# A change to a kernel

A Trainium2 kernel in Tile. Each change is traced through the code before it is run; then its result is given, and at the end why.

## The inputs

From the reference program:

~~~python
D_MODEL = 1024
BATCH = 1
SEQ = 512
DEPTH = 1
POOL_WINDOWS = (2, 4, 8, 16)
POOL_GROUPS = 4
POOL_W = D_MODEL // 2
POOL_GC = POOL_W // POOL_GROUPS
HEAD_DIM = 64
B_HEADS = 8
B_W = B_HEADS * HEAD_DIM
IDX_HEADS = 8
IDX_DIM = 32
DSA_TOPK = 256
C_HEADS = 8
C_KV_GROUPS = 2
C_W = C_HEADS * HEAD_DIM
KVW = C_KV_GROUPS * HEAD_DIM
CMP_LEN = 32
CMP_STRIDE = 16
SLC_LEN = 64
SLC_N = 16
WIN = 512
FORCE_BONUS = 1e4
N_BRANCH = 3
QBLK = 128
LN_EPS = 1e-5
NEG = -1e30
ALPHA = (2 * DEPTH) ** 0.25
BETA = (8 * DEPTH) ** -0.25
IN_WIDTHS = (POOL_W, POOL_W,
             B_W, HEAD_DIM, HEAD_DIM, B_W,
             IDX_HEADS * IDX_DIM, IDX_DIM, IDX_HEADS,
             C_W, KVW, KVW, KVW, KVW, KVW, KVW,
             C_HEADS * 3, C_W,
             N_BRANCH * D_MODEL)
N_IN = sum(IN_WIDTHS)
kernel_name = "hybrid_pool_dsa_nsa_deepnorm"
_drawn_inputs = setup_inputs
def setup_inputs(seed: int = 0) -> dict:
    key = jax.random.key(seed)
    ks = jax.random.split(key, 19)
    nrm = lambda k, shape, s: jax.random.normal(k, shape, jnp.float32) * s
    L, D = DEPTH, D_MODEL
    return {
        "x": nrm(ks[0], (BATCH, SEQ, D), 1.0),
        "w_in": nrm(ks[1], (L, D, N_IN), D ** -0.5),
        "b_in": nrm(ks[2], (L, N_IN), 0.02),
        "pool_w": nrm(ks[3], (L, POOL_GROUPS, POOL_GC, POOL_GC), POOL_GC ** -0.5),
        "pool_b": nrm(ks[4], (L, POOL_GROUPS, POOL_GC), 0.02),
        "pool_scale": 1.0 + nrm(ks[5], (L, POOL_W), 0.02),
        "cmp_pos_k": nrm(ks[6], (L, CMP_LEN, HEAD_DIM), 0.1),
        "cmp_pos_v": nrm(ks[7], (L, CMP_LEN, HEAD_DIM), 0.1),
        "cmp_w1_k": nrm(ks[8], (L, CMP_LEN * HEAD_DIM, HEAD_DIM), (CMP_LEN * HEAD_DIM) ** -0.5),
        "cmp_w2_k": nrm(ks[9], (L, HEAD_DIM, HEAD_DIM), HEAD_DIM ** -0.5),
        "cmp_w1_v": nrm(ks[10], (L, CMP_LEN * HEAD_DIM, HEAD_DIM), (CMP_LEN * HEAD_DIM) ** -0.5),
        "cmp_w2_v": nrm(ks[11], (L, HEAD_DIM, HEAD_DIM), HEAD_DIM ** -0.5),
        "w_proj_a": nrm(ks[12], (L, POOL_W, D), POOL_W ** -0.5 * BETA),
        "w_proj_b": nrm(ks[13], (L, B_W, D), B_W ** -0.5 * BETA),
        "w_proj_c": nrm(ks[14], (L, C_W, D), C_W ** -0.5 * BETA),
        "w_o": nrm(ks[15], (L, D, D), D ** -0.5 * BETA),
        "ln_g": 1.0 + nrm(ks[16], (L, D), 0.02),
        "ln_b": nrm(ks[17], (L, D), 0.02),
    }
def setup_inputs(seed=0):
    import zlib
    import numpy as np
    out = dict(_drawn_inputs(seed))
    spreads = {}
    factors = {'b_in': 8.0,
     'pool_b': 8.0,
     'pool_scale': 8.0,
     'cmp_pos_k': 8.0,
     'cmp_pos_v': 8.0,
     'cmp_w1_k': 8.0,
     'cmp_w2_k': 8.0,
     'cmp_w1_v': 4.354,
     'cmp_w2_v': 4.023,
     'w_proj_b': 3.043,
     'w_proj_c': 2.923,
     'ln_g': 2.86,
     'ln_b': 2.874}
    for name, (base, spread) in spreads.items():
        noise = np.random.default_rng([zlib.crc32(name.encode()), seed]).standard_normal(out[name].shape)
        drawn = base * np.exp(spread * noise) if base else spread * noise
        out[name] = __import__('jax').numpy.asarray(drawn.astype(out[name].dtype))
    for name, factor in factors.items():
        out[name] = (out[name] * factor).astype(out[name].dtype)
    return out
~~~

## The kernel

This version passes the check below. Parts that the changes do not touch are left out, as marked.

~~~python
from contextlib import ExitStack
import concourse.bass as bass
import concourse.tile as tile
from concourse import mybir
from concourse._compat import with_exitstack
F32 = mybir.dt.float32
F32R = mybir.dt.float32r
BF = mybir.dt.bfloat16
F16 = mybir.dt.float16
AF = mybir.ActivationFunctionType
OP = mybir.AluOpType
AX = mybir.AxisListType
PSUM = bass.MemoryType.PSUM
S = 512
D = 1024
NT = S // 128
KT = D // 128
NEG = -1e30
MARK = -3e38
PSC = 2.0 ** 14
ALPHA = 2.0 ** 0.25
NV = 352
I_IQ, I_KK, I_CQ, I_KC, I_VC, I_CZ, I_BQ, I_BZ, I_AX, I_AZ, I_G = (
    1, 3, 5, 9, 10, 11, 15, 19, 23, 27, 31)
NTILES = I_G + 24
EARLY = (0, I_KK)
@with_exitstack
def trunk(ctx, tc, a, out, dbg=None):
    nc = tc.nc
    dbg = dbg or (lambda *_: None)
    cp = ctx.enter_context(tc.tile_pool(name="cp", bufs=1))
    bp = ctx.enter_context(tc.tile_pool(name="bp", bufs=1))
    sp = ctx.enter_context(tc.tile_pool(name="sp", bufs=2))
    pd = ctx.enter_context(tc.tile_pool(name="pd", bufs=2, space=PSUM))
    pm = ctx.enter_context(tc.tile_pool(name="pm", bufs=1, space=PSUM))
    pq = ctx.enter_context(tc.tile_pool(name="pq", bufs=3, space=PSUM))
    pv = ctx.enter_context(tc.tile_pool(name="pv", bufs=2, space=PSUM))
    BUFS = {"x": 8, "wst": 2, "wh": 2, "wl": 2, "s": 3, "p": 2, "pt": 2, "q": 4, "k": 5, "z": 2, "y": 8, "b": 6}
    def big(tag, name, dt=F32, shape=(128, 2, 512)):
        return bp.tile(list(shape), dt, tag=tag, name=name, bufs=BUFS[tag])
# ... lines 41 to 44 left out
    def qps(name):
        return pq.tile([128, 512], F32, tag="pq", name=name)
    def mps(name):
        return pm.tile([128, 512], F32, tag="pm", name=name)
    def f(ap):
        return ap.bitcast(F32)
    def split(h, l, src):
        nc.scalar.activation(h, src, AF.Copy)
        nc.vector.tensor_sub(l, src, f(h))
    def mm3(ps, wh, wl, rh, rl, start, stop):
        nc.tensor.matmul(ps, wh, rh, start=start, stop=False)
        nc.tensor.matmul(ps, wh, rl, start=False, stop=False)
        nc.tensor.matmul(ps, wl, rh, start=False, stop=stop)
    def const(name):
        t = cp.tile(list(a[name].shape), F32, name=name)
        nc.sync.dma_start(t, a[name])
        return t
    POOL = [False]
    def load_w(src, n, tag="w"):
        st = big("wst", f"{tag}_st", F32, (128, 1024))
        h = big("wh", f"{tag}_h", F32R, (128, 1024))
        l = big("wl", f"{tag}_l", F32R, (128, 1024))
        with tc.high_priority():
            nc.sync.dma_start(st[:, :n], src)
            nc.scalar.activation(h[:, :n], st[:, :n], AF.Copy)
            eng = nc.gpsimd if POOL[0] else nc.vector
            eng.tensor_sub(l[:, :n], st[:, :n], f(h[:, :n]))
# ... lines 72 to 75 left out
    def load_x(k):
        st = big("b", "xst", F32, (128, 512))
        nc.sync.dma_start(st, a["xT"][:, k, :])
        split(xh[k // 2][:, k % 2, :], xl[k // 2][:, k % 2, :], st)
    def load_early(i, c, n):
        if c == 0:
            early[i] = [big(t, f"w{i}{t}", d, (128, 1024)) for t, d in (("wst", F32), ("wh", F32R), ("wl", F32R))]
        s = slice(c * 1024 // n, (c + 1) * 1024 // n)
        st, h, l = early[i]
        nc.sync.dma_start(st[:, s], a["wt"][i][:, s])
        split(h[:, s], l[:, s], st[:, s])
    with tc.high_priority():
        for k in range(KT):
            load_x(k)
            if k < 4:
                load_early(EARLY[k // 2], k % 2, 2)
    def X(part, k, s0=0, s1=S):
        return (xh, xl)[part][k // 2][:, k % 2, s0:s1]
    bias = const("bias")
    bhalf = cp.tile([128, NTILES], F32, name="bhalf")
    nc.vector.tensor_scalar(bhalf, bias, 0.5, None, op0=OP.mult)
    def dense(i, m=128, s0=0):
        wh, wl = early[i][1:] if i in early else load_w(a["wt"][i], 1024, f"w{i}")
        ps = dps(f"d{i}")
        n = S - s0
# ... lines 101 to 106 stand in the diff
    def lo(dst, src, b, h):
        nc.vector.scalar_tensor_tensor(dst, src, b, f(h), op0=OP.add, op1=OP.subtract)
    LOW, UPP = slice(0, 64), slice(64, 128)
    def keystack(name, ps, b, r):
        o = LOW if r == UPP else UPP
        kk = big("k", name, F32R)
        hi(kk[r, 0], ps[r], b[r])
        hi(kk[o, 0], ps[r], b[r])
        lo(kk[r, 1], ps[r], b[r], kk[r, 0])
# ... lines 116 to 125 stand in the diff
            lo(q[o, hh], ps[r], b[r], q[r, hh])
        return q
    VH = cp.tile([128, NT, 320], F16, name="vh")
    VL = cp.tile([128, NT, 320], F16, name="vl")
    IW = cp.tile([128, NT, 8], F32, name="iw")
    GS = cp.tile([128, NT, 24], F32, name="gs")
    vscale = cp.tile([128, 1], F32, name="vscale")
    yscale = cp.tile([128, 1], F32, name="yscale")
    ident = cp.tile([128, 128], F32, name="ident")
    def values():
        nc.sync.dma_start(ident, a["ident"])
        bve = big("b", "bve", F32, (128, NV))
        nc.sync.dma_start(bve, bass.AP(tensor=a["bve"].tensor, offset=a["bve"].offset, ap=[[0, 128], [1, NV]]))
        wv = []
# ... lines 140 to 160 stand in the diff
        e2 = sm("ve2", 1, 1)
        nc.vector.tensor_reduce(e2, vm, AX.X, OP.max)
        nc.vector.tensor_scalar(e2, e2, 2.0 ** -100, None, op0=OP.max)
        eb = sp.tile([128, 1], mybir.dt.uint32, name="eb", bufs=1)
        nc.vector.tensor_scalar(eb, e2.bitcast(mybir.dt.uint32), 0x7F800000, None, op0=OP.bitwise_and)
        nc.vector.reciprocal(vscale, eb.bitcast(F32))
        nc.vector.tensor_scalar(vscale, vscale, 2.0 ** 13, None, op0=OP.mult)
        nc.vector.tensor_scalar(yscale, eb.bitcast(F32), 2.0 ** -14 / PSC, None, op0=OP.mult)
        for i in range(2):
            t, v = slice(2 * i, 2 * i + 2), vv[i]
            nc.scalar.activation(VH[:, t], v[:, :, :320], AF.Copy, scale=vscale)
            nc.vector.scalar_tensor_tensor(VL[:, t], v[:, :, :320], vscale, VH[:, t], op0=OP.mult, op1=OP.subtract)
            nc.vector.tensor_scalar(IW[:, t], v[:, :, 320:328], 8 ** -0.5 * 32 ** -0.5, None, op0=OP.mult)
            nc.scalar.activation(GS[:, t], v[:, :, 328:352], AF.Tanh, scale=0.5)
        nc.vector.tensor_scalar(GS, GS, 1.0, PSC * 0.5, op0=OP.add, op1=OP.mult)
# ... lines 176 to 189 stand in the diff
            q = q2[:, hh % 2, :384]
            r = [slice(32 * (hh ^ z), 32 * (hh ^ z) + 32) for z in range(4)]
            l, o = (r[2], r[3]) if hh % 2 == 0 else (r[3], r[2])
            nc.gpsimd.memset(f(q[o]), 0.0)
            hi(q[r[0]], ps[r[0]], b[r[0]])
            if hh % 2:
                hi(q[r[1]], ps[r[0]], b[r[0]])
            else:
                nc.vector.tensor_scalar(q[r[1]], ps[r[0]], b[r[0]], None, op0=OP.add)
            lo(q[l], ps[r[0]], b[r[0]], q[r[0]])
            QI.append(q)
    def index_scores(j):
        n = (j + 1) * 128
        acc = cp.tile([128, n], F32, name=f"acc{j}")
        for h in range(8):
            ps = qps(f"is{j}{h}")[:, :n]
            nc.tensor.matmul(ps, QI[h][:, (j - 1) * 128:j * 128], KI[:, :n], start=True, stop=True)
            rel = big("b", "rel", F32, (128, 512))[:, :n]
            nc.scalar.activation(rel, ps, AF.Relu)
            if h == 0:
# ... lines 210 to 215 stand in the diff
        negm[j] = acc
    def topk_round(j):
        m8 = sm("m8", 8, 6)
        nc.vector.max(m8, negm[j])
        nc.vector.match_replace(negm[j], m8, negm[j], MARK)
    def topk_end(j):
        nc.vector.tensor_scalar(negm[j], negm[j], MARK, NEG, op0=OP.not_equal, op1=OP.mult)
        dbg(f"negm{j}", negm[j])
# ... lines 224 to 240 stand in the diff
            for hf in range(2):
                nc.vector.scalar_tensor_tensor(
                    bk[64 * hf:64 * hf + 64, g],
                    ps[r, 16 * hf:16 * hf + 496].rearrange("p (n l) -> p n l", l=16), b[r],
                    pos[r, None, 16 * hf:16 * hf + 16].to_broadcast([64, 31, 16]),
                    op0=OP.add, op1=OP.add)
# ... lines 247 to 255 stand in the diff
        nc.vector.memset(z, 0.0)
        for g in range(2):
            c = slice(31 * g, 31 * g + 31)
            nc.vector.scalar_tensor_tensor(z[:, g, :, :31], th[:, None, c].to_broadcast([64, 4, 31]), 1.0,
                                           ps[:, None, c].to_broadcast([64, 4, 31]), op0=OP.add, op1=OP.mult)
# ... lines 261 to 283 stand in the diff
            if p < 2:
                nc.vector.tensor_sub(v32, v32, v1)
# ... lines 286 to 303 stand in the diff
                h = u * nh + i
                ps = qps("qk" + nm)[:, :n]
# ... lines 306 to 312 stand in the diff
                nc.scalar.activation(s[:, i], s[:, i], AF.Exp, scale=0.125, bias=nb[:, i:i + 1],
                                     accum_out=den[:, i:i + 1])
            r = sm("r", 4)
            nc.vector.reciprocal(r[:, :nh], den[:, :nh])
            if gate is None:
                nc.vector.tensor_scalar(r[:, :nh], r[:, :nh], PSC, None, op0=OP.mult)
            else:
                nc.vector.tensor_mul(r[:, :nh], r[:, :nh], gate[:, u * nh:(u + 1) * nh])
# ... lines 321 to 344 stand in the diff
                nc.tensor.matmul(ps[:, j, h, :], q, KCL[:, g, :], start=False, stop=True)
        s = big("b", "cs", F32, (128, 4, 4, 32))
        for j in range(NT):
            nc.vector.tensor_add(s[:, j], ps[:, j], mcmp[:, j, None, :].to_broadcast([128, 4, 32]))
        sv = s.rearrange("p j h n -> p (j h) n")
        mx, den, r = sm("cmx", 16, 1), sm("cden", 16, 1), sm("cr", 16, 1)
        nc.vector.tensor_reduce(mx, sv, AX.X, OP.max)
        nc.vector.tensor_sub(sv, sv, mx[:, :, None].to_broadcast([128, 16, 32]))
        nc.scalar.activation(sv, sv, AF.Exp, scale=0.125)
        nc.vector.tensor_reduce(den, sv, AX.X, OP.add)
        nc.vector.reciprocal(r, den)
        rv = r.rearrange("p (j h) -> p j h", h=4)
        nc.vector.tensor_mul(rv, rv, GS[:, :, 12 * g:12 * g + 12:3])
        nc.vector.tensor_scalar(rv[:, 0], rv[:, 0], rowv, None, op0=OP.mult)
        nc.vector.tensor_mul(sv, sv, r[:, :, None].to_broadcast([128, 16, 32]))
        p = big("b", "cpp", F16, (128, 2, 512))
        s2 = s.rearrange("p j h n -> p (j h n)")
        nc.scalar.activation(p[:, 0], s2, AF.Copy)
        nc.vector.tensor_sub(p[:, 1], s2, p[:, 0])
        pt = sp.tile([128, 8, 128], F16, name="cpt", bufs=1)
        nc.sync.dma_start_transpose(pt, p.rearrange("p z n -> p (z n)"))
        return pt
    def cmp_av(acc, j, g, pt):
        for e in range(2):
            for z, vp in ((0, 0), (0, 1), (0, 2), (1, 0), (1, 1)):
                nc.tensor.matmul(acc[:, e, :], VC[vp][:, g, 2 * e:2 * e + 2, :].rearrange("p a d -> p (a d)"),
                                 pt[:, 4 * z + j, :], start=False, stop=False, skip_group_check=True)
    def finish(acc, j, Z, y):
        c = slice(j * 128, j * 128 + 128)
        nc.vector.scalar_tensor_tensor(y[:, :, c], acc, yscale, Z[:, :, c], op0=OP.mult, op1=OP.mult)
    def psum_acc(name):
        return pv.tile([128, 2, 128], F32, tag="pv", name=name)
    YA = []
    PL = {}
# ... lines 379 to 392 stand in the diff
        for i in range(g + 1):
            nxt = big("b", "xs", F32, (128, 512))
            sft = 1 << i
            nc.gpsimd.tensor_add(nxt[:, sft:], cur[:, sft:], cur[:, :S - sft])
            nc.gpsimd.tensor_copy(nxt[:, :sft], cur[:, :sft])
            cur = nxt
        e = sm("pe", 16, 1)
        nc.vector.tensor_mul(e[:, :w - 1], cur[:, :w - 1], PL["rcnt"][:, :w - 1])
        nc.vector.tensor_sub(e[:, :w - 1], e[:, :w - 1], x0[:, :w - 1])
        nc.vector.scalar_tensor_tensor(x0, cur, 1.0 / w, x0, op0=OP.mult, op1=OP.subtract)
        nc.vector.tensor_copy(x0[:, :w - 1], e[:, :w - 1])
# ... lines 404 to 410 stand in the diff
        ph, pl = big("b", "ph", F32R, (128, 512)), big("b", "pl", F32R, (128, 512))
# ... lines 412 to 427 stand in the diff
    def branch_d(d, br, Y, t, dst):
        wh, wl = load_w(a["wp"][br, d], 512, f"wp{br}")
        ps = dps("pp")
        for e in range(4):
# ... lines 432 to 530 stand in the diff
        YS[br] = []
        for g in range(2):
            h, l = big(t, f"yh{br}{g}", F32R), big(t, f"yl{br}{g}", F32R)
            split(h, l, src[g])
            YS[br].append((h, l))
# ... lines 536 to 545 stand in the diff
    lng, lnb = big("y", "lng", F32, (128, 1024)), big("y", "lnb", F32, (128, 1024))
    for t_, nme in ((lng, "ln_g"), (lnb, "ln_b")):
        nc.sync.dma_start(t_, bass.AP(tensor=a[nme].tensor, offset=a[nme].offset, ap=[[0, 128], [1, D]]))
    Zt = [big(t, f"z{i}", F32, (128, 1024)) for i, t in enumerate("szzy")]
    for t in range(NT):
        nc.sync.dma_start(Zt[t], a["x"][t * 128:(t + 1) * 128, :])
        nc.gpsimd.tensor_scalar(Zt[t], Zt[t], ALPHA, 1.0, op0=OP.mult, op1=OP.mult)
# ... lines 553 to 560 stand in the diff
            WO.append((h, l))
        for t in range(NT):
            ps = dps("wo")
            c = slice(t * 128, (t + 1) * 128)
            for k in range(KT):
                wh, wl = WO[k // 2]
                mm3(ps, MH[k // 4][:, k % 4, c], ML[k // 2][:, k % 2, c], wh[:, k % 2], wl[:, k % 2],
                    k == 0, k == KT - 1)
            z = Zt[t][:, hf * 512:(hf + 1) * 512]
            nc.vector.scalar_tensor_tensor(z, ps, 0.5, z, op0=OP.mult, op1=OP.add)
            if hf == 0:
                continue
            z = Zt[t]
            st = sm("bst", 12)
            for q in range(2):
                nc.vector.bn_stats(st[:, 6 * q:6 * q + 6], z[:, 512 * q:512 * q + 512])
            mv, ve, y, e = sm("mv", 2), sm("ve", 1), sm("rs", 1), sm("nw", 1)
            nc.vector.bn_aggr(mv, st)
            nc.vector.tensor_scalar(ve, mv[:, 1:2], 1e-5, None, op0=OP.add)
            nc.scalar.activation(y, ve, AF.Sqrt)
            nc.vector.reciprocal(y, y)
            nc.vector.tensor_mul(e, y, y)
            nc.vector.tensor_mul(e, e, ve)
            nc.vector.tensor_scalar(e, e, -0.5, 1.5, op0=OP.mult, op1=OP.add)
            nc.vector.tensor_mul(y, y, e)
            for q in range(2):
                c = slice(512 * q, 512 * q + 512)
                nc.vector.scalar_tensor_tensor(z[:, c], z[:, c], mv[:, 0:1], lng[:, c], op0=OP.subtract, op1=OP.mult)
            for q in range(2):
                c = slice(512 * q, 512 * q + 512)
                nc.vector.scalar_tensor_tensor(z[:, c], z[:, c], y, lnb[:, c], op0=OP.mult, op1=OP.add)
                nc.sync.dma_start(out[t * 128:(t + 1) * 128, c], z[:, c])
def layout(v):
    import numpy as np
    v = {k: np.asarray(x) for k, x in v.items()}
# ... lines 596 to 603 left out
    tiles = [np.concatenate([col["b_k"], col["i_k"], col["i_k"]])]
    tiles += np.split(col["i_q"], 2)
    for g in range(2):
        tiles.append(np.concatenate([col[n][64 * g:64 * g + 64] for n in ("c_ks", "c_kw")]))
    for n in ("c_q", "c_kc", "c_vc", "c_z", "b_q", "b_z", "a_x", "a_z"):
        tiles += np.split(col[n], len(col[n]) // 128)
    for d in range(8):
        tiles += [col["g"][1024 * br + 128 * d:1024 * br + 128 * d + 128] for br in range(3)]
    ix = np.stack(tiles)
    vi = np.concatenate([col[n] for n in ("b_v", "c_vs", "c_vw", "i_w", "c_g")])
    c = np.ascontiguousarray
    r = {
        "x": x,
        "xT": c(x.T.reshape(8, 128, S).transpose(1, 0, 2)),
        "wt": c(w.reshape(8, 128, -1)[:, :, ix].transpose(2, 1, 0, 3).reshape(NTILES, 128, 1024)),
        "bias": c(b[ix].T),
        "wve": c(w[:, vi].reshape(8, 128, NV).transpose(1, 0, 2)),
        "bve": c(b[vi]),
# ... lines 622 to 637 left out
    r["cmask"] = np.concatenate([np.zeros((128, 384), f4), np.where(t[None] <= t[:, None], 0, NEG).astype(f4)], 1)
# ... lines 639 to 645 left out
    return {k: c(x) for k, x in r.items()}
def kernel(**inputs):
    import concourse.bacc as _bacc
    from concourse.bass_utils import run_bass_kernel_spmd as _run
    nc = _bacc.Bacc("TRN2", target_bir_lowering=False, num_devices=1)
    arrays, args = {}, {}
    for name, v in layout(inputs).items():
        arrays[f"in_{name}_dram"] = v
        args[name] = nc.dram_tensor(f"in_{name}_dram", v.shape, mybir.dt.from_np(v.dtype), kind="ExternalInput").ap()
    out = nc.dram_tensor("out_0_dram", (S, D), F32, kind="ExternalOutput").ap()
    with tile.TileContext(nc, schedule_with_timeline_sim=True) as tc:
        trunk(tc, args, out)
    r = _run(nc, [arrays], core_ids=[0])
    return r.results[0]["out_0_dram"].reshape(1, S, D)
~~~

## The check

Each version is built for the chip and then run in the instruction-level simulator with its race detector on. The run must end, and the outputs must be finite and agree with the reference within bounds. A version can fail by a data race, a semaphore race, a deadlock, NaN or inf, wrong values, a read of memory that it has not written, or a refusal by the build. The simulator fills memory that was never written with NaN and refuses most reads of bytes that still belong to an earlier tile. Tile gives a tile its slot at its first write; tiles of one tag take their slots in the order in which the code first writes them, while other ready work may be reordered; a deadlock over slots is found when the kernel is built. The race detector takes semaphore waits and drains, with what follows from them, as order. Queue order serves between TensorE's matmuls and transposes, except in the row-tile case below; on another engine it does not order a compute instruction's write after an earlier compute instruction's read, whatever the distance. It also counts as data races, when nothing orders them, two engines on one PSUM bank and 32-partition quadrant, reads included; two matmuls from different row tiles of one tiling mode into one bank and quadrant; and two Pool instructions in which different Q7 cores both read or both write the same 16 partitions, the cores being counted from each operand's start partition. A wait on an engine's compute instruction covers its earlier compute instructions. Most reads of SBUF or PSUM bytes last written under another tensor's name are refused, padding included.

## Change 1, to the kernel above

~~~diff
--- before.py
+++ after.py
@@ -101,6 +101,7 @@
         for k in range(KT):
             w = slice(k * 128, k * 128 + m)
             mm3(ps[:m, :n], wh[:, w], wl[:, w], X(0, k, s0), X(1, k, s0), k == 0, k == KT - 1)
+            yield
         return ps[:, :n], bias[:, i:i + 1]
     def hi(dst, src, b):
         nc.scalar.activation(dst, src, AF.Identity, bias=b)
@@ -116,10 +117,10 @@
         nc.scalar.activation(kk[o, 1], f(kk[r, 1]), AF.Copy)
         return kk
     def keypair(g):
-        ps, b = dense(I_KK + g)
+        ps, b = yield from dense(I_KK + g)
         return [keystack(f"kk{g}{i}", ps, b, (LOW, UPP)[i]) for i in range(2)]
     def queries(i, name):
-        ps, b = dense(i)
+        ps, b = yield from dense(i)
         q = big("q", name, F32R)
         for hh, r, o in ((0, LOW, UPP), (1, UPP, LOW)):
             hi(q[r, hh], ps[r], b[r])
@@ -140,21 +141,28 @@
         for c in range(4):
             st = big("wst", f"wvst{c}", F32, (128, 2, NV))
             h = big("y", f"wvh{c}", F32R, (128, 2, NV))
-            l = big("y", f"wvl{c}", F32R, (128, 2, NV))
+            if c % 2 == 0:
+                l2 = big("pt", f"wvl{c}", F32R, (128, 4, NV))
+            l = l2[:, c % 2 * 2:c % 2 * 2 + 2]
             with tc.high_priority():
                 nc.sync.dma_start(st, a["wve"][:, 2 * c:2 * c + 2, :])
                 split(h, l, st)
             wv.append((h, l))
         vv = [big("s", f"v32{i}", F32, (128, 2, NV)) for i in range(2)]
         mx = sm("vmx", NT, 1)
-        for t in range(NT):
-            ps = qps(f"ve{t}")[:, :NV]
+        for ts in ((0, 1, 2), (3,)):
+            ps = {t: qps(f"ve{t}")[:, :NV] for t in ts}
             for k in range(KT):
-                mm3(ps, X(0, k, t * 128, t * 128 + 128), X(1, k, t * 128, t * 128 + 128),
-                    wv[k // 2][0][:, k % 2, :], wv[k // 2][1][:, k % 2, :], k == 0, k == KT - 1)
-            v = vv[t // 2][:, t % 2]
-            nc.vector.tensor_add(v, ps, bve)
-            nc.vector.tensor_reduce(mx[:, t:t + 1], v[:, :320], AX.X, OP.max, apply_absolute_value=True)
+                for t in ts:
+                    mm3(ps[t], X(0, k, t * 128, t * 128 + 128), X(1, k, t * 128, t * 128 + 128),
+                        wv[k // 2][0][:, k % 2, :], wv[k // 2][1][:, k % 2, :], k == 0, k == KT - 1)
+                    yield
+            for t in ts:
+                v = vv[t // 2][:, t % 2]
+                nc.vector.tensor_add(v, ps[t], bve)
+                nc.vector.tensor_reduce(mx[:, t:t + 1], v[:, :320], AX.X, OP.max, apply_absolute_value=True)
+        yield
+        yield
         nc.vector.tensor_reduce(mx[:, :1], mx, AX.X, OP.max)
         vm = mps("vmt")[:, :128]
         nc.tensor.transpose(vm, mx[:, :1].to_broadcast([128, 128]), ident)
@@ -176,14 +184,14 @@
     KI = cp.tile([128, 512], F32R, name="ki")
     QI, KB, negm = [], [], {}
     def dsa_keys():
-        ps, b = dense(0, m=96)
+        ps, b = yield from dense(0, m=96)
         hi(KI[64:96], ps[64:96], b[64:96])
         hi(KI[0:32], ps[64:96], b[64:96])
         lo(KI[32:64], ps[64:96], b[64:96], KI[64:96])
         lo(KI[96:128], ps[64:96], b[64:96], KI[64:96])
         KB.append(keystack("kb", ps, b, LOW))
     def index_queries(i):
-        ps, b = dense(I_IQ + i, s0=128)
+        ps, b = yield from dense(I_IQ + i, s0=128)
         for hh in range(4):
             if hh % 2 == 0:
                 q2 = big("y", f"qi{i}{hh}", F32R)
@@ -210,6 +218,7 @@
                 nc.vector.tensor_scalar(acc, rel, IW[:, j, 0:1], None, op0=OP.mult)
             else:
                 nc.vector.scalar_tensor_tensor(acc, rel, IW[:, j, h:h + 1], acc, op0=OP.mult, op1=OP.add)
+            yield
         dg = acc[:, j * 128:n]
         nc.vector.tensor_add(dg, dg, cmask[:, 384:512])
         dbg(f"score{j}", acc)
@@ -224,17 +233,15 @@
     KCH = cp.tile([128, 2, 32], F32R, name="kch")
     KCL = cp.tile([128, 2, 32], F32R, name="kcl")
     VC = [cp.tile([128, 2, 4, 64], BF, name=f"vc{p}") for p in range(3)]
-    def compress(i, nm, m):
+    CP = {}
+    def compress_in(i, nm):
         pos = const("pos" + nm)
         w1s = big("y", "w1s", F32, (128, 16, 64))
         w1h = big("y", "w1h", F32R, (128, 16, 64))
         w1l = big("y", "w1l", F32R, (128, 16, 64))
         nc.sync.dma_start(w1s, a["w1" + nm])
         split(w1h, w1l, w1s)
-        w2s, w2h, w2l = (big("b", n, d, (64, m)) for n, d in (("w2s", F32), ("w2h", F32R), ("w2l", F32R)))
-        nc.sync.dma_start(w2s, a["w2" + nm])
-        split(w2h, w2l, w2s)
-        ps, b = dense(i)
+        ps, b = yield from dense(i)
         bk = big("y", "bk", F32, (128, 2, 31, 16))
         for g in range(2):
             r = (LOW, UPP)[g]
@@ -247,9 +254,17 @@
         bh = big("y", "bkh", F32R, (128, 62, 16))
         bl = big("y", "bkl", F32R, (128, 62, 16))
         split(bh, bl, bk.rearrange("p g n l -> p (g n) l"))
+        CP[nm] = w1h, w1l, bh, bl
+    def compress_mid(nm, m):
+        w2s, w2h, w2l = (big("b", n, d, (64, m)) for n, d in (("w2s", F32), ("w2h", F32R), ("w2l", F32R)))
+        nc.sync.dma_start(w2s, a["w2" + nm])
+        split(w2h, w2l, w2s)
+        w1h, w1l, bh, bl = CP[nm]
         ps = mps("cp" + nm)[:64, :62]
         for l in range(16):
             mm3(ps, w1h[:, l, :], w1l[:, l, :], bh[:, :, l], bl[:, :, l], l == 0, l == 15)
+            if l % 4 == 3:
+                yield
         th = sp.tile([64, 62], F32, name="th", bufs=1)
         nc.scalar.activation(th, ps, AF.Tanh, scale=0.5)
         z = big("b", "hz", F32, (64, 2, 4, 32))
@@ -261,23 +276,23 @@
         zh = big("b", "hth", F32R, (64, 2, 4, 32))
         zl = big("b", "htl", F32R, (64, 2, 4, 32))
         split(zh, zl, z)
-        return zh, zl, w2h, w2l
+        CP[nm] = zh, zl, w2h, w2l
     def compress_k():
-        HH, HL, w2h, w2l = compress(I_KC, "k", 128)
+        HH, HL, w2h, w2l = CP["k"]
         ps = mps("kc")[:, :64].rearrange("p (g n) -> p g n", g=2)
         mm3(ps, w2h, w2l, HH[:, :, 0, :], HL[:, :, 0, :], True, True)
         nc.scalar.activation(KCH, ps, AF.Copy, scale=0.5)
         nc.vector.scalar_tensor_tensor(KCL, ps, 0.5, f(KCH), op0=OP.mult, op1=OP.subtract)
+        yield
     def compress_v():
-        HH, HL, w2h, w2l = compress(I_VC, "v", 64)
+        HH, HL, w2h, w2l = CP["v"]
         bmask = const("bmask")
         v32 = sp.tile([128, 2, 64], F32, name="vc32", bufs=1)
+        ps = mps("vc")[:, :128].rearrange("p (g d) -> p g d", g=2)
         for g in range(2):
-            ps = mps("vc")[:, :64]
-            mm3(ps, HH[:, g].rearrange("p r n -> p (r n)"), HL[:, g].rearrange("p r n -> p (r n)"),
+            mm3(ps[:, g], HH[:, g].rearrange("p r n -> p (r n)"), HL[:, g].rearrange("p r n -> p (r n)"),
                 w2h, w2l, True, True)
-            nc.vector.tensor_scalar(v32[:, g], ps, vscale, 0.5, op0=OP.mult, op1=OP.mult)
-        dbg("vc32", v32)
+        nc.vector.tensor_scalar(v32, ps, vscale, 0.5, op0=OP.mult, op1=OP.mult)
         for p in range(3):
             v1 = sp.tile([128, 2, 64], BF, name="vc1", bufs=2)
             nc.vector.tensor_copy(v1, v32)
@@ -286,18 +301,23 @@
             for g in range(2):
                 nc.vector.tensor_mul(VC[p][:, g], v1[:, g, None, :].to_broadcast([128, 4, 64]),
                                      bmask[:, :, None].to_broadcast([128, 4, 64]))
+        yield
     def silu2(i, dst):
-        ps, b = dense(i)
+        ps, b = yield from dense(i)
         nc.scalar.activation(dst, ps, AF.Tanh, scale=0.5, bias=bhalf[:, i:i + 1])
         nc.gpsimd.tensor_scalar(dst, dst, 1.0, 1.0, op0=OP.add, op1=OP.mult)
         nc.vector.scalar_tensor_tensor(dst, ps, b, dst, op0=OP.add, op1=OP.mult)
-    def unit(nm, acc, j, Q, K, mask, vcol, gate, start, between):
-        n = (j + 1) * 128
-        nk = j + 1
-        nsub = 1 if j < 2 else 2
-        nh = 4 // nsub
-        pt = big("pt", "pt" + nm, F16, (128, 2 * nsub * nh * nk, 128))
-        for u in range(nsub):
+    class Unit:
+        def __init__(self, nm, acc, j, Q, K, mask, vcol, gate, start):
+            self.nm, self.acc, self.j, self.Q, self.K = nm, acc, j, Q, K
+            self.mask, self.vcol, self.gate, self.start = mask, vcol, gate, start
+            self.nsub = 1 if j < 2 else 2
+            self.pt = None
+        def front(self, u):
+            nm, j, Q, K, gate = self.nm, self.j, self.Q, self.K, self.gate
+            n, nk = (j + 1) * 128, j + 1
+            nsub = self.nsub
+            nh = 4 // nsub
             s = big("s", "s" + nm, F32, (128, nh, n))
             mx, den = sm("mx", 4), sm("den", 4)
             for i in range(nh):
@@ -306,7 +326,8 @@
                 q = Q[h // 2][:, h % 2, j * 128:(j + 1) * 128]
                 nc.tensor.matmul(ps, q, K[:, 0, :n], start=True, stop=False)
                 nc.tensor.matmul(ps, q, K[:, 1, :n], start=False, stop=True)
-                nc.vector.tensor_tensor_reduce(s[:, i], ps, mask, 1.0, -3e38, OP.add, OP.max, mx[:, i:i + 1])
+                nc.vector.tensor_tensor_reduce(s[:, i], ps, self.mask, 1.0, -3e38, OP.add, OP.max, mx[:, i:i + 1])
+                yield
             nb = sm("nb", 4)
             nc.vector.tensor_scalar(nb[:, :nh], mx[:, :nh], -0.125, None, op0=OP.mult)
             for i in range(nh):
@@ -321,24 +342,29 @@
             p = big("p", "p" + nm, F16, (128, 2, nh, n))
             for i in range(nh):
                 nc.scalar.activation(p[:, 0, i], s[:, i], AF.Copy, scale=r[:, i:i + 1])
-                last = nc.vector.scalar_tensor_tensor(p[:, 1, i], s[:, i], r[:, i:i + 1], p[:, 0, i],
-                                                      op0=OP.mult, op1=OP.subtract)
+                self.last = nc.vector.scalar_tensor_tensor(p[:, 1, i], s[:, i], r[:, i:i + 1], p[:, 0, i],
+                                                           op0=OP.mult, op1=OP.subtract)
             m = 2 * nh * nk
-            nc.sync.dma_start_transpose(pt[:, u * m:(u + 1) * m, :], p.rearrange("p z i n -> p (z i n)"))
-            between(last)
-        if nsub == 1:
-            pw = pt.rearrange("p (z s i k) t -> p z i k s t", z=2, s=2, i=2)
-        else:
-            pw = pt.rearrange("p (s z i k) t -> p z i k s t", s=2, z=2, i=2)
-        for k in range(nk):
-            for z, v in ((0, VH), (0, VL), (1, VH)):
-                for hf in range(2):
-                    nc.tensor.matmul(acc[64 * hf:64 * hf + 64], v[:, k, vcol:vcol + 64], pw[:, z, hf, k],
-                                     start=start, stop=False, skip_group_check=True)
-                start = False
+            if u == 0:
+                self.pt = big("pt", "pt" + nm, F16, (128, nsub * m, 128))
+            nc.sync.dma_start_transpose(self.pt[:, u * m:(u + 1) * m, :], p.rearrange("p z i n -> p (z i n)"))
+        def back(self):
+            if self.nsub == 1:
+                pw = self.pt.rearrange("p (z s i k) t -> p z i k s t", z=2, s=2, i=2)
+            else:
+                pw = self.pt.rearrange("p (s z i k) t -> p z i k s t", s=2, z=2, i=2)
+            start = self.start
+            for k in range(self.j + 1):
+                for z, v in ((0, VH), (0, VL), (1, VH)):
+                    for hf in range(2):
+                        nc.tensor.matmul(self.acc[64 * hf:64 * hf + 64], v[:, k, self.vcol:self.vcol + 64],
+                                         pw[:, z, hf, k], start=start, stop=False, skip_group_check=True)
+                    start = False
+                yield
     def cmp_probs(g, Q):
         ps = mps("sc").rearrange("p (j h n) -> p j h n", j=4, h=4)
         for j in range(NT):
+            yield
             for h in range(4):
                 q = Q[h // 2][:, h % 2, j * 128:(j + 1) * 128]
                 nc.tensor.matmul(ps[:, j, h, :], q, KCH[:, g, :], start=True, stop=False)
@@ -379,14 +405,14 @@
     def pool_setup():
         plw = big("b", "plw", F32, (128, 4, 128))
         nc.sync.dma_start(plw, a["pool_w"])
-        pl = big("k", "plhl", F32R, (128, 2, 4, 128))
+        pl = big("y", "plhl", F32R, (128, 2, 4, 128))
         split(pl[:, 0], pl[:, 1], plw)
         PL["w"] = pl
         for n in ("pool_b", "pool_scale", "rcnt"):
             PL[n] = const(n)
     def pool_x(g):
         w = 2 << g
-        ps, b = dense(I_AX + g)
+        ps, b = yield from dense(I_AX + g)
         x0 = big("b", "x0", F32, (128, 512))
         nc.scalar.activation(x0, ps, AF.Identity, bias=b)
         cur = x0
@@ -404,7 +430,7 @@
         PL["x", g] = x0
     def pool_z(g):
         z = PL["z", g] = big("b", "za", F32, (128, 512))
-        silu2(I_AZ + g, z)
+        yield from silu2(I_AZ + g, z)
         nc.gpsimd.tensor_scalar(z, z, PL["pool_scale"][:, g:g + 1], 0.5, op0=OP.mult, op1=OP.mult)
     def pool_y(g):
         z = PL["z", g]
@@ -412,16 +438,16 @@
         split(ph, pl, PL["x", g])
         ps = mps("pool")
         mm3(ps, PL["w"][:, 0, g], PL["w"][:, 1, g], ph, pl, True, True)
+        yield
         nc.vector.scalar_tensor_tensor(z, ps, PL["pool_b"][:, g:g + 1], z, op0=OP.add, op1=OP.mult)
         if g % 2 == 0:
-            t = ("k", "q")[g // 2]
-            YA.append((big(t, f"yah{g}", F32R), big(t, f"yal{g}", F32R)))
+            YA.append((big("k", f"yah{g}", F32R), big("k", f"yal{g}", F32R)))
         split(YA[g // 2][0][:, g % 2], YA[g // 2][1][:, g % 2], z)
         dbg(f"ya{g}", z)
     M32 = []
     def gate_d(d, br):
         i = I_G + 3 * d + br
-        ps, b = dense(i)
+        ps, b = yield from dense(i)
         t = big("b", "tg", F32, (128, 512))
         nc.scalar.activation(t, ps, AF.Tanh, scale=0.5, bias=bhalf[:, i:i + 1])
         return t
@@ -432,99 +458,159 @@
             w = slice(e * 128, e * 128 + 128)
             yh, yl = Y[e // 2]
             mm3(ps, wh[:, w], wl[:, w], yh[:, e % 2], yl[:, e % 2], e == 0, e == 3)
+            yield
         nc.vector.scalar_tensor_tensor(dst, t, 1.0, ps, op0=OP.add, op1=OP.mult)
     tga = {}
     def merge_g(d):
-        tga[d] = gate_d(d, 0)
+        tga[d] = yield from gate_d(d, 0)
     def merge_a(d):
         if d + 1 < KT:
-            merge_g(d + 1)
+            yield from merge_g(d + 1)
         t = tga[d]
         if d % 2 == 0:
             M32.append(big("y", f"m{d}"))
-        branch_d(d, 0, YA, t, M32[d // 2][:, d % 2])
+        yield from branch_d(d, 0, YA, t, M32[d // 2][:, d % 2])
     kk, qc, qb, zc, zb, cpt = {}, {}, {}, {}, {}, {}
     YC, YB = [], []
     def gate(d, g, i, e, name):
         if e == 0:
             d[g] = big("z", name)
-        silu2(i, d[g][:, e])
+        yield from silu2(i, d[g][:, e])
     def f_kk(g):
-        kk[g] = keypair(g)
+        kk[g] = yield from keypair(g)
     def f_qc(g, e):
-        qc.setdefault(g, []).append(queries(I_CQ + 2 * g + e, f"cq{g}{e}"))
+        q = yield from queries(I_CQ + 2 * g + e, f"cq{g}{e}")
+        qc.setdefault(g, []).append(q)
     def f_qb(g, e):
-        qb.setdefault(g, []).append(queries(I_BQ + 2 * g + e, f"bq{g}{e}"))
+        q = yield from queries(I_BQ + 2 * g + e, f"bq{g}{e}")
+        qb.setdefault(g, []).append(q)
     def f_zc(g, e):
-        gate(zc, g, I_CZ + 2 * g + e, e, f"zc{g}")
+        yield from gate(zc, g, I_CZ + 2 * g + e, e, f"zc{g}")
     def f_zb(g, e):
-        gate(zb, g, I_BZ + 2 * g + e, e, f"zb{g}")
+        yield from gate(zb, g, I_BZ + 2 * g + e, e, f"zb{g}")
     def f_cp(g):
-        cpt[g] = cmp_probs(g, qc[g])
-    class Fill:
-        def __init__(self, items, every, late=0.0):
-            self.items, self.every, self.n = list(items), every, -late
-        def __call__(self, last=None):
-            self.n += self.every
-            while self.items and self.n >= 1:
-                self.n -= 1
-                fn, *args = self.items.pop(0)
-                fn(*args)
+        cpt[g] = yield from cmp_probs(g, qc[g])
+    def f_pool():
+        pool_setup()
+        return
+        yield
+    flags = set()
+    class Stream:
+        def __init__(self, items):
+            self.items, self.cur, self.credit, self.done = list(items), None, 0.0, set()
+        def step(self, n=1.0):
+            self.credit += n
+            while self.credit >= 1:
+                if self.cur is None:
+                    while self.items and isinstance(self.items[0], str) and self.items[0] in flags:
+                        self.items.pop(0)
+                    if not self.items or isinstance(self.items[0], str):
+                        self.credit = 0
+                        return False
+                    self.key = self.items.pop(0)
+                    self.cur = self.key[0](*self.key[1:])
+                try:
+                    next(self.cur)
+                    self.credit -= 1
+                except StopIteration:
+                    self.cur = None
+                    self.done.add((self.key[0].__name__, *(z for z in self.key[1:] if isinstance(z, int))))
+            return True
+        def until(self, *keys):
+            while any(k not in self.done for k in keys):
+                assert self.step(1.0), keys
         def rest(self):
-            for fn, *args in self.items:
-                fn(*args)
+            while self.step(1.0):
+                pass
     cmask = const("cmask")
-    dsa_keys()
-    f_kk(0)
-    values()
-    f_qc(0, 0)
-    f_qc(0, 1)
+    ctx.enter_context(tc.manual_schedule(engines={mybir.EngineType.PE}))
+    st = Stream([(dsa_keys,)])
+    st2 = Stream([(f_kk, 0)])
+    for _ in range(KT + 1):
+        st.step()
+        st2.step()
+    Stream([(index_queries, 0), (f_qc, 0, 0), (values,), (index_queries, 1), (f_qc, 0, 1)]).rest()
     mcmp, rowv = const("mcmp"), const("rowv")
-    def nsa(g, fill, js):
-        YC.append(big("y", f"yc{g}"))
-        def end(j, acc):
-            cmp_av(acc, j, g, cpt[g])
-            finish(acc, j, zc[g], YC[g])
-        before = None
-        for j in js:
-            acc = psum_acc(f"yc{g}{j}")
+    POOL[0] = True
+    F = Stream([(compress_in, I_KC, "k"), (compress_in, I_VC, "v"), (f_zc, 0, 0), (compress_mid, "k", 128),
+                (f_zc, 0, 1), (compress_k,), (compress_mid, "v", 64), (f_qc, 1, 0), (compress_v,), (f_cp, 0),
+                (f_qc, 1, 1), (f_kk, 1), (f_pool,), (pool_x, 0), (f_zc, 1, 0), (pool_x, 1), (f_zc, 1, 1), (f_cp, 1),
+                (pool_z, 0), "c0", (pool_y, 0), (pool_z, 1), (f_qb, 0, 0), (f_qb, 0, 1), (pool_y, 1),
+                (f_zb, 0, 0), (f_zb, 0, 1), (pool_x, 2), (merge_g, 0), (pool_x, 3), "c1",
+                (pool_z, 2), (pool_y, 2), (pool_z, 3), (f_qb, 1, 0), (pool_y, 3),
+                (f_qb, 1, 1), (f_zb, 1, 0), (f_zb, 1, 1)] +
+               [(merge_a, d) for d in range(KT)])
+    ix = Stream([(index_scores, j) for j in (1, 2, 3)])
+    while ix.step():
+        F.step(0.8)
+    rounds = [(topk_round, j) for _ in range(16) for j in (1, 2, 3)] + [(topk_end, j) for j in (1, 2, 3)]
+    tkn = [0.0]
+    def tk(n):
+        tkn[0] += n
+        while rounds and tkn[0] >= 1:
+            tkn[0] -= 1
+            fn, j = rounds.pop(0)
+            fn(j)
+    work = []
+    for g in range(2):
+        for j in (3, 2, 1, 0):
+            for br in range(2):
+                work.append(("c", g, j, br))
+    for g in range(2):
+        for j in range(NT):
+            work.append(("b", g, j, 0))
+    LAG = 2
+    backs = []
+    accs = {}
+    nsub = 0
+    def tick(n):
+        F.step(n)
+    def flush(limit):
+        while backs and backs[0][0] <= limit:
+            _, un, w = backs.pop(0)
+            kind, g, j, br = w
+            for _ in un.back():
+                tick(RATE[kind] * 0.1)
+            if kind == "b":
+                F.until(("f_zb", g, 0), ("f_zb", g, 1))
+                finish(un.acc, j, zb[g], YB[g])
+            elif br == 1:
+                F.until(("f_cp", g), ("compress_v",), ("f_zc", g, 0), ("f_zc", g, 1))
+                cmp_av(un.acc, j, g, cpt[g])
+                finish(un.acc, j, zc[g], YC[g])
+                if j == 0:
+                    flags.add(f"c{g}")
+    RATE = {"c": 8.0, "b": 9.0}
+    for w in work:
+        kind, g, j, br = w
+        if kind == "c":
+            if br == 0:
+                accs[w[:3]] = psum_acc(f"yc{g}{j}")
+            F.until(*([("f_kk", g)] if g else []), *([("f_qc", g, e) for e in range(2)] if g else []))
+            if j == 3 and br == 0:
+                YC.append(big("y", f"yc{g}"))
             gv = GS[:, j, :].rearrange("p (h b) -> p h b", b=3)
-            for br in range(2):
-                unit(f"c{g}{j}{br}", acc, j, qc[g], kk[g][br], cmask[:, (3 - j) * 128:], 64 + 128 * br + 64 * g,
-                     gv[:, 4 * g:4 * g + 4, 1 + br], br == 0, fill)
-            if before:
-                end(*before)
-            before = (j, acc)
-        end(*before)
-    POOL[0] = True
-    tk = Fill([(topk_round, j) for _ in range(16) for j in (1, 2, 3)] + [(topk_end, j) for j in (1, 2, 3)], 2.7, 2.7 * 5)
-    def paced(fill, tk):
-        def go(last):
-            fill()
-            with tc.issue_after(last.ins):
-                tk()
-        return go
-    fill = Fill([(compress_k,), (index_queries, 0), (compress_v,), (index_queries, 1), (f_cp, 0), (index_scores, 1),
-                 (index_scores, 2), (f_zc, 0, 0), (index_scores, 3), (f_zc, 0, 1),
-                 (f_qc, 1, 0), (f_qc, 1, 1), (f_kk, 1), (f_zc, 1, 0), (f_zc, 1, 1), (pool_setup,),
-                 (pool_x, 0), (pool_z, 0), (pool_x, 1), (pool_y, 0), (pool_z, 1)], 1.9)
-    nsa(0, paced(fill, tk), (3, 2, 1, 0))
-    fill.rest()
-    fill = Fill([(f_cp, 1), (f_qb, 0, 0), (f_qb, 0, 1), (f_zb, 0, 0), (f_zb, 0, 1),
-                 (pool_x, 2), (pool_y, 1), (pool_z, 2), (pool_x, 3), (pool_y, 2), (pool_z, 3), (merge_g, 0),
-                 (pool_y, 3)], 1.1)
-    nsa(1, paced(fill, tk), (3, 2, 1, 0))
-    fill.rest()
-    tk.rest()
-    fill = Fill([(f_qb, 1, 0), (f_qb, 1, 1), (f_zb, 1, 0), (f_zb, 1, 1)] +
-                [(merge_a, d) for d in range(KT)], 1.0)
-    for g in range(2):
-        YB.append(big("y", f"yb{g}"))
-        for j in range(NT):
-            acc = psum_acc(f"yb{g}{j}")
-            unit(f"b{g}{j}", acc, j, qb[g], KB[0], cmask[:, 384:] if j == 0 else negm[j], 0, None, True, fill)
-            finish(acc, j, zb[g], YB[g])
-    fill.rest()
+            un = Unit(f"c{g}{j}{br}", accs[w[:3]], j, qc[g], kk[g][br], cmask[:, (3 - j) * 128:],
+                      64 + 128 * br + 64 * g, gv[:, 4 * g:4 * g + 4, 1 + br], br == 0)
+        else:
+            F.until(("f_qb", g, 0), ("f_qb", g, 1))
+            if j == 0:
+                YB.append(big("y", f"yb{g}"))
+            if j:
+                tk(100)
+            un = Unit(f"b{g}{j}", psum_acc(f"yb{g}{j}"), j, qb[g], KB[0], cmask[:, 384:] if j == 0 else negm[j],
+                      0, None, True)
+        for u in range(un.nsub):
+            for _ in un.front(u):
+                tick(RATE[kind] * 0.6 / (4 // un.nsub))
+            with tc.issue_after(un.last.ins):
+                tk(2.3)
+            nsub += 1
+            tick(RATE[kind] * 0.15)
+            flush(nsub - LAG)
+        backs.append((nsub, un, w))
+    flush(1000)
+    F.rest()
     POOL[0] = False
     YS = {}
     for br, (src, t) in ((1, (YB, "q")), (2, (YC, "k"))):
@@ -536,10 +622,14 @@
     MH = [big("pt", f"mh{i}", F32R, (128, 4, 512)) for i in range(2)]
     ML = [big(t, f"ml{i}", F32R) for i, t in enumerate("sspp")]
     for d in range(KT):
-        tg = {br: gate_d(d, br) for br in (2, 1)}
+        tg = {}
+        def gates_d():
+            for br in (2, 1):
+                tg[br] = yield from gate_d(d, br)
+        Stream([(gates_d,)]).rest()
         m = M32[d // 2][:, d % 2]
         for br in (2, 1):
-            branch_d(d, br, YS[br], tg[br], tg[br])
+            Stream([(branch_d, d, br, YS[br], tg[br], tg[br])]).rest()
             nc.gpsimd.tensor_add(m, m, tg[br])
         split(MH[d // 4][:, d % 4], ML[d // 2][:, d % 2], m)
         dbg(f"m{d}", m)
@@ -553,8 +643,7 @@
     for hf in range(2):
         WO = []
         for c in range(4):
-            tag = "x" if hf == 0 or c < 0 else "x"
-            h, l = big(tag, f"woh{hf}{c}", F32R), big(tag, f"wol{hf}{c}", F32R)
+            h, l = big("x", f"woh{hf}{c}", F32R), big("x", f"wol{hf}{c}", F32R)
             st = big("wst", "wo_st", F32)
             nc.sync.dma_start(st, a["wo"][hf, c])
             split(h, l, st)
~~~

### Trace

1. Hunks in order.
 - `dense` becomes a generator, as do its callers.
 - `values` puts the low halves of its weights in tag "pt" (two `(128, 4, NV)` tiles), groups `ts` as (0,1,2) and (3,), and holds three "pq" banks.
 - `index_scores` yields once per head.
 - `compress` splits into `compress_in` ("y") and `compress_mid` ("b", "pm"). `compress_v` writes both groups into one "pm" bank.
 - `unit` becomes `Unit.front`/`back`.
 - `plhl` moves from "k" to "y"; all of YA moves to "k".
 - `Fill` becomes `Stream` with flags "c0"/"c1". TensorE runs under `manual_schedule`; backs lag by 2.
 - The tail drives generators through `Stream(...).rest()`; the "x" tag expression is simplified.

2. Generator mechanics. Does `st`/`st2` with 9 steps finish `dsa_keys` and `f_kk`? `dense` yields 8 times; the ninth `next` runs the consumers and raises StopIteration, so KB and `kk[0]` exist. `f_pool` has `return` before `yield`, still a generator. `while ix.step()` ends on the 25th step, after the tail of j=3, so `negm` holds 1, 2, 3 before `rounds` use them. Each name is bound before its use.

3. `values`. A "pt" tile is 4*352*4 = 5632 bytes; the largest other pt is 32*128*2 = 8192, so the slot does not grow. Two pt tiles meet bufs 2. Three "pq" tiles live together meet bufs 3, and t=3 waits for a reader of t=0. Each accumulates in its own bank, so interleaved `start` flags do not disturb one another. Each l2 half is written by its own `split`.

4. `compress_v`: do two `start=True` groups in one bank lose data? g=0 finishes before g=1 starts. The Trainium skill (PSUM) says `first_mm` clears bits, not data, and the columns are disjoint. The one read covers both. Closed.

5. Tag "y", 8 slots. Order: qi×2, wvh×4, qi×2. `compress_in` k takes the four wvh slots for w1s, w1h, w1l, bk; bh takes the slot of w1s; bl must await a QI tile, last read by j=3. Does TensorE reach j=3 first? The stream F gets 24*0.8, about 19 yields: 8 (k), 8 (v), 3 of `f_zc`. `compress_mid`, the first TensorE reader of bl, comes later. The third dense needs one "pd" bank; k's bank is freed once bk is written, and bk has a slot. After j=3 four QI slots and k's bk go to bl and v's w1s, w1h, w1l, bk. v's bh takes the slot of w1s; v's bl waits on `compress_mid("k")`, whose operands are all written. No cycle.

6. "y" later: plhl, yc0, yc1, yb0, yb1, m×4 make nine names. m0 comes in `merge_a(0)`, after `pool_y 3` in F, which is the last reader of plhl. Eight live, eight slots. lng, lnb and one Zt come after the YS splits free four.

7. Tag "b", 6 slots. `compress_mid("k")` writes w2s, w2h, w2l, hz, hth, htl: six, w2s and hz freed soon. For v, two slots are free and the third awaits `compress_k`, earlier in TensorE order. Pool: at `pool_y 2` the live ones are x0(2), tg0, x0(3), za2, ph, then pl. That reads as seven. Correction: `split(ph, pl, PL["x", g])` writes ph first, then pl. The list recounted is x0(2), x0(3), tg0, za2 = 4, plus ph and pl = 6. It fits. At `pool_x 3`: x0(2), tg0, x0(3), and two of the xs chain = 5.

8. `cpt` has bufs=1, and `f_cp 1` runs before "c0". Its transpose must wait for the last g=0 `cmp_av`. Does TensorE wait on it earlier? Its first reader is g=1's `cmp_av`, emitted after. Meanwhile cpp holds a "b" slot: x0(0), x0(1), cpp, za0 = 4, after which F stops at "c0". No cycle.

9. Tags k, q, z. k: kb, kk0×2, kk1×2 = 5; YA's first pair comes after "c0", its second after "c1", when the kk readers are already emitted. q: qc0×2, qc1×2; qb0 follows "c0", qb1 follows "c1". z: zc0, zc1, then zb0 after "c0", zb1 after "c1". Each awaited reader is already emitted, and those of k and q precede on TensorE. `plhl` leaving k is needed for this count, and it has left.

10. "pt" with LAG 2. A(j=3): nsub 2. B's second sub-unit makes nsub 4, and `flush(2)` runs A's back before C. At j=1: D is stamped 8, E 9. F's front asks for a third pt while D and E live; then nsub 10 and `flush(8)` runs D's back. F's transpose waits on that back. D's back needs D's pt, and TensorE work before it (score matmuls, dense) needs "pq", "pd" and weights, none of them F's pt. g=1's first unit: G and H live, its pt waits on G; `flush(11)` after u=0 emits G's back before front(1). Closed. "p" (2) and "s" (3) hold at most delayed copies; score matmuls ahead of the back need s for one sub-unit only.

11. Flags and `until`. "c0" is set in the flush of (c,0,0,1). b units ask for `f_qb 0` (after "c0", before "c1") and `f_qb 1` (after "c1"); by then those flushes have run, since b g=1 follows five b sub-units. `f_cp 1` and `f_kk 1` lie before "c0". The assertion holds. `tk`: 24 c sub-units at 2.3 give 55 against 51 rounds, and `tk(100)` backs that up before j≥1.

12. "pm" (1) and "pv" (2). F is sequential, so cp, kc, vc, sc, pool follow one another, and each is read without needing the next. accs: two units share one bank, `start` only for br 0; the bank is next reused after `finish`. Two engines on one bank remain ordered through Tile's tracking.

13. Forecast. No count exceeds its slots, no read lacks its writer, and no new operand is illegal. The riskiest access is the write of k's `bl` in "y", which waits on QI; it is closed by the 0.8 pacing, which keeps `compress_mid` behind all of `index_scores`. A residual risk lies in the builder's treatment of the manual TensorE order. A pass is expected.

Verdict before the run: it passes the check (chance of passing: 82 in 100).

### Result

The version passed the check.

## Why change 1 passed

A near version deadlocked:

~~~text
DeadlockException: Deadlock detected!
Tile wvh3_331 (needed by I-334, InstActivation from kernel.py::52) is waiting for a slot of tag 'y' of pool 'bp' (bufs=8); all of that tag's slots are held by qi00_255, qi02_264, wvh0_313, wvh1_319, wvh2_325, wvl0_314, wvl1_320, wvl2_326.
Tile w10_st_675 (needed by I-678, InstDMACopy from kernel.py::68) is waiting for a slot of tag 'wst' of pool 'bp' (bufs=2); all of that tag's slots are held by w9_st_575, wvst3_330.
Tile w9_h_576 (needed by I-579, InstActivation from kernel.py::69) is waiting for a slot of tag 'wh' of pool 'bp' (bufs=2); all of that tag's slots are held by w2_h_468, w6_h_517.
[cut]
~~~

From that version to this one (the hunks that bear on the fault; 6 others are left out):

~~~diff
--- before.py
+++ after.py
@@ -142,5 +142,7 @@
             st = big("wst", f"wvst{c}", F32, (128, 2, NV))
             h = big("y", f"wvh{c}", F32R, (128, 2, NV))
-            l = big("y", f"wvl{c}", F32R, (128, 2, NV))
+            if c % 2 == 0:
+                l2 = big("pt", f"wvl{c}", F32R, (128, 4, NV))
+            l = l2[:, c % 2 * 2:c % 2 * 2 + 2]
             with tc.high_priority():
                 nc.sync.dma_start(st, a["wve"][:, 2 * c:2 * c + 2, :])
~~~

The easiest place to break is tag "y", with 8 slots, during `values`. TensorE follows the written order there: `(index_queries, 0)`, `(f_qc, 0, 0)`, `(values,)`, `(index_queries, 1)`. The two QI tiles of the first item are still awaited by `index_scores`, which comes after `values`. `values` cannot finish without all four weight chunks.

In the near version high and low halves both sat in "y", so two QI tiles plus eight halves asked for ten slots. Its message prints exactly that: `wvh3_331` waits, and the holders are qi00, qi02, wvh0 to wvh2 and wvl0 to wvl2. None of them can be freed before wvh3 is written. The "wst" and "wh" waits likely follow: w2 belongs to the second `index_queries`, queued behind `values`.

Here `l2 = big("pt", f"wvl{c}", F32R, (128, 4, NV))` puts the low halves into two "pt" tiles, for which bufs is 2. "y" then holds two QI and four wvh, six, and the second `index_queries` brings it to eight.

The rule, that a slot stays held until its last reader, comes from the code's tags and the message. The near version gave no program, so nothing reached a chip.

The trace in hindsight. The forecast was right. Steps 3 and 5 decided it: two "pt" tiles for two slots, and "qi×2, wvh×4, qi×2" for eight "y" slots, the very place where the near version stopped.

Step 7 is false at "That reads as seven": the list x0(2), tg0, x0(3), za2, ph, pl has six names, as its own recount then gives. Step 11 is false at "five b sub-units": b with g=0 has 1+1+2+2, six. Flag "c1" is set at sub-unit 26, the second of them, so the conclusion stands.

The pass settles step 13's doubt about the manual TensorE order for this build. Steps 5 and 10 lean on `dps`, which is left out.

To carry over. When a change fixes TensorE order by hand, count for each tag the tiles already written whose last reader comes later in that order, and add all tiles that the next item's TensorE work ahead of those readers must hold at once; the sum must fit bufs.
